# A change to a kernel

A Trainium2 kernel in raw Bass. Each change is traced through the code before it is run; then its result is given, and at the end why.

## The inputs

From the reference program:

~~~python
D_MODEL = 2048
BATCH = 1
SEQ = 256
DEPTH = 2
F32 = jnp.float32
ALPHA = (2.0 * DEPTH) ** 0.25
BETA = (8.0 * DEPTH) ** -0.25
RWKV_HEAD_DIM = 64
RWKV_DIM = D_MODEL // 2
RWKV_HEADS = RWKV_DIM // RWKV_HEAD_DIM
DECAY_LORA = 96
ICL_LORA = 96
GATE_LORA = 256
W_DECAY_SCALE = 0.606531
RWKV_GN_EPS = 64e-5
RWKV_SHIFT_COLS = 3 * RWKV_DIM + DECAY_LORA + ICL_LORA + GATE_LORA
GLA_HEADS = 4
GLA_VDIM = D_MODEL // 2
GLA_KDIM = GLA_VDIM // 2
GLA_DK = GLA_KDIM // GLA_HEADS
GLA_DV = GLA_VDIM // GLA_HEADS
GLA_GATE_LORA = 16
GLA_GATE_NORMALIZER = 16.0
GLA_CHUNK = 64
AB_IN = RWKV_SHIFT_COLS + 2 * GLA_KDIM + GLA_VDIM + GLA_GATE_LORA + GLA_VDIM
AB_OUT = RWKV_DIM + GLA_VDIM
DIFF_HEAD_DIM = 64
DIFF_V_DIM = 2 * DIFF_HEAD_DIM
DIFF_HEADS = D_MODEL // DIFF_V_DIM
DIFF_Q_DIM = DIFF_HEADS * 2 * DIFF_HEAD_DIM
DIFF_VDIM_TOT = DIFF_HEADS * DIFF_V_DIM
Q_BLOCK = 128
ROPE_THETA = 10000.0
D_FF = -(-(8 * D_MODEL) // (3 * 256)) * 256
N_EVEN = (DEPTH + 1) // 2
~~~

The reference program's inputs, by name, type and shape:

~~~text
x: float32 [1, 256, 2048]
c: float32 [1, 2048]
ada_w: float32 [2, 2, 2048, 6144]
ada_b: float32 [2, 2, 6144]
ln_g: float32 [2, 2, 2048]
ln_b: float32 [2, 2, 2048]
ffn_w_in: float32 [2, 2048, 11264]
ffn_w_out: float32 [2, 5632, 2048]
ab_w_in: float32 [1, 2048, 6608]
ab_w_out: float32 [1, 2048, 2048]
rwkv_mu: float32 [1, 3520]
rwkv_w0: float32 [1, 2, 1024]
rwkv_w_up: float32 [1, 2, 96, 1024]
rwkv_a0: float32 [1, 1024]
rwkv_a_up: float32 [1, 96, 1024]
rwkv_g_up: float32 [1, 256, 1024]
rwkv_k_k: float32 [1, 1024]
rwkv_k_a: float32 [1, 1024]
rwkv_r_k: float32 [1, 16, 64]
rwkv_gn_g: float32 [1, 1024]
rwkv_gn_b: float32 [1, 1024]
gla_gate_up: float32 [1, 2, 16, 512]
gla_gate_b: float32 [1, 2, 512]
gla_norm_g: float32 [1, 256]
diff_w_in: float32 [1, 2048, 6144]
diff_w_out: float32 [1, 2048, 2048]
diff_lambda: float32 [1, 4, 64]
diff_subln_g: float32 [1, 128]
~~~

## The kernel

This version passes the check below. Parts that the changes do not touch are left out, as marked.

~~~python
from contextlib import ExitStack
import numpy as np
import concourse.bass as bass
from concourse import mybir
ALU = mybir.AluOpType
ACT = mybir.ActivationFunctionType
F32 = mybir.dt.float32
F32R = mybir.dt.float32r
AX_X = mybir.AxisListType.X
P = 128
D = 2048
SEQ = 256
NT = SEQ // P
KT = D // P
W = 512
# ... lines 16 to 19 left out
RW = D // 2
PAIRS = RW // P
LORA = 96
GATE = 256
Z_WD = 3 * RW
# ... lines 25 to 27 left out
GH = 4
DK = 128
DV = 256
# ... lines 31 to 33 left out
GLORA = 16
# ... lines 35 to 37 left out
CH = 64
NCH = SEQ // CH
# ... lines 40 to 48 left out
T_MU, T_W0, T_A0, T_KK, T_KA, T_RK, T_GNG, T_GNB = 128, 156, 172, 180, 188, 196, 204, 212
T_GB, T_NG, T_SUB, T_C = 220, 228, 230, 231
T_ADA = 247
T_N = T_ADA + 192
# ... lines 53 to 86 left out
def build_trunk(nc, x_in, c_in, ada_w, ada_b, ln_g, ln_b, ffn_w_in, ffn_w_out, ab_w_in, ab_w_out,
# ... lines 88 to 90 left out
    with ExitStack() as ctx:
        def sb(name, shape, dt=F32, stack=ctx):
            return stack.enter_context(nc.sbuf_tensor("s_" + name, shape, dt))
# ... lines 94 to 96 left out
        tab = sb("tab", [P, T_N])
# ... lines 98 to 126 left out
        r2 = ExitStack()
# ... lines 128 to 133 left out
        r2 = ExitStack()
        rows = sb("rows", [P, 4, P], stack=r2)
        r2.close()
        r2 = ExitStack()
# ... lines 138 to 164 left out
        R_yn = sb("R_yn", [P, NCH, CH], stack=r2)
        R_st = sb("R_st", [P, NCH, 6], stack=r2)
        R_mv = sb("R_mv", [P, NCH, 2], stack=r2)
        R_bonus = sb("R_bonus", [P, 3, SEQ], stack=r2)
        R_g = sb("R_g", [P, 4, SEQ], stack=r2)
# ... lines 170 to 178 stand in the diff
        L_pad3 = sb("L_pad3", [P, 760], stack=r2)
# ... lines 180 to 187 left out
        A_on = wide[:, 0:1024].rearrange("p (b i n) -> p b i n", b=2, i=NT)
# ... lines 189 to 194 stand in the diff
        L_S = adawf[:, 1024:2560].rearrange("p (d c n) -> p d c n", d=2, n=DV)
        L_o = adawf[:, 2560:3584].rearrange("p (b i n) -> p b i n", b=2, n=DV)
# ... lines 197 to 203 stand in the diff
        R_up = rawf[:, 6 * NU * P:6 * NU * P + 5 * P].rearrange("p (a n) -> p a n", n=P)
# ... lines 205 to 210 left out
        pa = ctx.enter_context(nc.psum_tensor("pa", [P, 2, W], F32))
        pb = ctx.enter_context(nc.psum_tensor("pb", [P, 2, W], F32))
        py = ctx.enter_context(nc.psum_tensor("py", [P, 2, W], F32))
        pt = ctx.enter_context(nc.psum_tensor("pt", [P, 2, W], F32))
        L1, L2, L3 = py[:, 0], pt[:, 0], pa[:, 0]
        C1, C2 = pb[:, 0], pb[:, 1]
        P1, P2, P3 = py[:, 1], pt[:, 1], pa[:, 1]
        G_gate, G_qk = (P2, P1, P3, P2), (L2, L1, L2, P2)
# ... lines 219 to 225 left out
        eye2 = cst[:, C_I2:C_I2 + CH]
# ... lines 227 to 269 left out
        rk_turned = sem("rk_turned")
# ... lines 271 to 292 left out
        bonus_out = sem("bonus_out")
# ... lines 294 to 297 left out
        tail_done = sem("tail_done")
# ... lines 299 to 305 left out
        gla_in = sem("gla_in")
        head_done = sem("head_done")
        g_logit = sem("g_logit")
# ... lines 309 to 311 left out
        g_x = sem("g_x")
        g_soft = sem("g_soft")
        g_logs = sem("g_logs")
        g_exps = sem("g_exps")
        g_prod = sem("g_prod")
# ... lines 317 to 321 left out
        g_states = sem("g_states")
# ... lines 323 to 373 left out
        s_ready = sem("s_ready")
# ... lines 375 to 379 left out
        def load_unit(sp, c, s, src, width=W, first=False):
# ... lines 381 to 391 left out
        def low(dve, c, s, width=W):
            dve.wait_ge(hi_done, c * 4 + s + 1)
            dve.tensor_tensor(wl[:, s % 2, :, 0:width], raw[:, s, :, 0:width],
                              wh[:, s % 2, :, 0:width].bitcast(F32), ALU.subtract).then_inc(lo_done, 1)
# ... lines 396 to 427 left out
        def cond_step(dve, u):
            part_step(dve, u, u // 2, u % 2, u % 16, u // 16)
        def part_cols(pe, g, bank=None):
# ... lines 431 to 433 left out
            bank = pt[:, 1] if bank is None else bank
# ... lines 435 to 438 left out
        def part_store(dve, g, bank=None):
            bank = pt[:, 1] if bank is None else bank
            dve.wait_ge(ada_cols, g + (FIRST_JOBS + 1))
            dve.tensor_tensor(ada_flat[:, bass.ds(g * 16 + 32, 16)], bank[:, 0:16],
                              tab[:, bass.ds(g * 16 + (T_ADA + 32), 16)], ALU.add).then_inc(ada_out, 1)
        def cond_cols(pe, j, first=False, bank=None):
# ... lines 445 to 447 left out
            bank = pt[:, 1] if bank is None else bank
# ... lines 449 to 452 left out
        def cond_store(dve, j, bank=None):
            bank = pt[:, 1] if bank is None else bank
# ... lines 455 to 457 left out
        def multiply(pe, c, s, lhs, bank, width=W, start=True, stop=True, tile0=None, k0=None,
                     free=None):
# ... lines 460 to 475 left out
        def project(pe, c, n, lhs, done, free, bank, width=W, call=None, between=None, ready=None):
# ... lines 477 to 578 left out
        def gate_pe(pe, n, g, bank, late=False):
# ... lines 580 to 590 left out
        def gate_act(act, n, g, bank):
            act.wait_ge(gate_mm, n * 4 + g + 1)
            act.activation(gate_bc[:, g * W:(g + 1) * W], bank, ACT.Copy, bias=1.0).then_inc(gate_out, 1)
# ... lines 594 to 615 left out
        def end_last(dve, i, bank, free, scale):
            cols = slice(3 * W, 4 * W)
            dve.tensor_tensor(ysum[:, i, cols], bank, gate_bc[:, cols], ALU.mult).then_inc(free, 1)
# ... lines 619 to 650 left out
        def out_sp(sp, c0, wv, first=0):
# ... lines 652 to 682 left out
        def out_pe(pe, c0, n0, n, ready=None, last=None):
            def between(q, s):
                if last is not None and q == 0 and s == 0:
                    last()
                if last is not None and q == 0 and s == 2:
                    pe.wait_ge(head_done, GH)
# ... lines 689 to 715 left out
        def in_act(act, c0, dest):
# ... lines 717 to 726 left out
            act.activation(A_lam[0:1, 258:260], A_lam[0:1, 256:258], ACT.Exp).then_inc(lam_exp, 1)
# ... lines 728 to 863 left out
        def ffn_pe(pe, c0, f, u0, n, p0):
            def turn(g):
                pe.wait_ge(pb_free, g * 2 + 4)
                for k in range(UK):
                    bank = pt[:, 0] if k < 2 else pb[:, 0]
                    for i in range(NT):
                        at = (k % 2) * SEQ + i * P
                        mm = pe.transpose(bank[:, at:at + P], gu[:, i, k * P:(k + 1) * P], ident)
# ... lines 872 to 904 left out
        def vectors():
# ... lines 906 to 908 left out
            yield T_MU + 24, rwkv_mu[0:1, Z_WD:Z_AD]
# ... lines 910 to 916 left out
            yield T_GNG, rwkv_gn_g[0].rearrange("(k p) -> k p", p=P)
# ... lines 918 to 926 left out
        def _(sp):
# ... lines 928 to 948 left out
                        load_part(sp, u, u % 2, parts[group // 3, group % 3, u % 16])
# ... lines 950 to 959 stand in the diff
            out_sp(sp, 13, ab_wo, first=1)
# ... lines 961 to 976 left out
        def _(pool):
# ... lines 978 to 998 left out
            for h in range(GH):
# ... lines 1000 to 1025 left out
        def _(act):
            act.wait_ge(tab_turned, 1)
            act.activation(tab[:], pa[:, 0, 0:T_N], ACT.Copy).then_inc(tab_copied, 1)
            act.wait_ge(tab_copied, 1)
            act.activation(silu_c[:], tab[:, T_C:T_C + KT], ACT.Silu).then_inc(silu_ready, 1)
# ... lines 1031 to 1066 left out
            def z_copy(m):
                act.wait_ge(rk_turned, m + 1)
# ... lines 1069 to 1077 left out
            def decays(m):
# ... lines 1079 to 1081 left out
                for j in range(2):
                    ins = act.activation(R_lw[:, j], P3[:, j * SEQ:(j + 1) * SEQ], ACT.Sigmoid,
                                         bias=tab[:, T_W0 + 8 * j + m:T_W0 + 8 * j + m + 1])
                ins.then_inc(up_act, 1)
            def rates(n):
# ... lines 1087 to 1089 left out
                if n > 3:
                    act.wait_ge(tail_done, n - 3)
                act.activation(R_lw[:, 2], P1[:, 0:SEQ], ACT.Sigmoid, bias=tab[:, T_A0 + n:T_A0 + n + 1])
# ... lines 1093 to 1102 left out
            def norm_exp(n):
                act.activation(R_rn[:], R_rn[:], ACT.Exp, scale=-0.5).then_inc(rn_ready, 1)
            def exps(n):
# ... lines 1106 to 1108 left out
                if n > 2:
                    act.wait_ge(s_ready, 3 * (n - 2))
                act.activation(e1_at, R_cs[:].rearrange("p d (c n) -> p d c n", n=CH), ACT.Exp, scale=-DECAY)
                act.activation(R_e2[:], R_cs[:], ACT.Exp, scale=DECAY)
# ... lines 1113 to 1115 left out
            def turned_ab(t, part):
                act.wait_ge(ab_turned, 2 * t + part + 1)
                bank = (P2, P3)[part]
                act.activation(R_AT[:, t % 2, part * NCH:(part + 1) * NCH].rearrange("p u s n -> p (u s n)"), bank,
# ... lines 1120 to 1141 left out
            def gla_gate_act():
                act.wait_ge(gg_turned, 1)
                act.activation(L_gg[0:GLORA], P1[0:GLORA, 0:SEQ], ACT.Copy).then_inc(gg_ready, 1)
            def gla_exp(pair):
                act.wait_ge(g_x, pair + 1)
                b = L_b[:, 2 * pair:2 * pair + 2]
                act.activation(b, b, ACT.Exp, scale=-1.0)
            def gla_ln(pair):
                b = L_b[:, 2 * pair:2 * pair + 2]
                act.activation(b, b, ACT.Ln, bias=1.0).then_inc(g_soft, 1)
            def gla_qk(h):
                act.wait_ge(g_turned, h + 1)
                if h == 0:
                    act.wait_ge(ab_ready, PAIRS)
# ... lines 1156 to 1171 stand in the diff
            def gla_kdt(h):
                act.wait_ge(g_kdt_done, h + 1)
                act.activation(L_kdt[:, h % 2].rearrange("p d i n -> p (d i n)"), G_kdt, ACT.Copy).then_inc(g_kdt, 1)
# ... lines 1175 to 1182 left out
            def gla_head(h):
                act.wait_ge(g_oT, h + 1)
                for j in range(2):
                    ins = act.activation(xf[:, 8 + 2 * h + j], G_turn[:, j * SEQ:(j + 1) * SEQ], ACT.Identity,
                                         scale=tab[:, T_NG + j:T_NG + j + 1])
                ins.then_inc(head_done, 1)
            def split_high(g):
                if g >= 4:
                    act.wait_ge(head_done, g - 3)
                elif g == 0:
                    act.wait_ge(tail_done, PAIRS)
                act.activation(hth[:, 2 * g:2 * g + 2], xf[:, 2 * g:2 * g + 2], ACT.Copy).then_inc(split_hi, 1)
# ... lines 1195 to 1197 left out
            for t in range(-2, PAIRS + 1):
# ... lines 1199 to 1208 left out
                if chain:
# ... lines 1210 to 1215 stand in the diff
                        load_up(m)
# ... lines 1217 to 1227 left out
                    chain_u(c, 1)
# ... lines 1229 to 1245 stand in the diff
                    norm_exp(n)
# ... lines 1247 to 1252 stand in the diff
                if chain:
                    chain_x(c, 3)
                if lev and t < PAIRS - 1:
# ... lines 1256 to 1261 stand in the diff
                    turned_ab(t, 1)
# ... lines 1263 to 1269 left out
                    turned_ab(t, 1)
# ... lines 1271 to 1285 stand in the diff
                    level_v(n, 0)
# ... lines 1287 to 1289 left out
            for h in range(GH):
# ... lines 1291 to 1305 stand in the diff
            high(act, 13, 1)
            gla_head(GH - 1)
            split_high(7)
# ... lines 1309 to 1326 left out
            def exps(h):
# ... lines 1328 to 1330 left out
                for c in range(2):
                    for i in range(NT):
                        m = 2 * c + i
                        act.activation(A_p[:, h % 2, c, i], at_scores_bank(h, c)[:, i * SEQ:(i + 1) * SEQ], ACT.Exp,
# ... lines 1335 to 1348 left out
            def split_high(m):
                act.wait_ge(at_scaled, 2 * m + 2)
                act.activation(hth[:, 2 * m:2 * m + 2], A_t2[:, m % 2], ACT.Copy).then_inc(at_hi, 1)
            for h in range(-3, DH + 2):
# ... lines 1353 to 1360 left out
                if h - 2 > 0 and h % 2:
                    split_high((h - 3) // 2)
# ... lines 1363 to 1370 left out
        def _(dve):
# ... lines 1372 to 1374 left out
            dve.tensor_scalar(hmu[:], tab[:, T_MU:T_MU + 28], 0.5, None, ALU.mult)
            dve.tensor_scalar(omu[:], tab[:, T_MU:T_MU + 28], -1.0, 1.0, ALU.mult, ALU.add)
            dve.tensor_scalar(neg[:, 0:8], tab[:, T_KK:T_KK + 8], 256.0, None, ALU.mult)
            dve.tensor_scalar(neg[:, 24:32], tab[:, T_KA:T_KA + 8], -1.0, 1.0, ALU.mult, ALU.add)
# ... lines 1379 to 1442 left out
            def clamp(n):
                dve.wait_ge(ss_done, n + 1)
                dve.tensor_scalar(R_rn[:], P3[:, 0:SEQ], 65536e-24, None, ALU.max).then_inc(ss_clamped, 1)
            def keys(n):
                dve.wait_ge(up_act, 2 * n + 2)
                dve.tensor_scalar(R_ks[:], R_lw[:, 2], tab[:, T_KA + n:T_KA + n + 1], neg[:, 24 + n:25 + n], ALU.mult, ALU.add)
# ... lines 1449 to 1451 left out
            def unit_keys(n):
# ... lines 1453 to 1456 left out
                dve.scalar_tensor_tensor(R_rkr[:], R_rk[:, 0], tab[:, T_RK + n:T_RK + n + 1], R_ks[:], ALU.mult, ALU.mult)
# ... lines 1458 to 1473 left out
            def masked(p, part):
                d = part % 2
                mask = cst[:, C_SCORE + d * P:C_SCORE + (d + 1) * P].unsqueeze(1).to_broadcast((P, NCH, P))
                bank = (P2, P3, P2, P1)[part]
                to = R_GA[:, p % 3] if part < 2 else R_GB[:, p % 2]
                dve.wait_ge(scores_done, 4 * p + part + 1)
                dve.tensor_tensor(to[:, d * NCH:(d + 1) * NCH], bank.rearrange("p (c n) -> p c n", n=P), mask,
                                  ALU.mult).then_inc(g_ready, 1)
            def first(n):
# ... lines 1483 to 1488 left out
                dve.tensor_tensor(R_W[:], R_C0[:], eye2.unsqueeze(1).to_broadcast((P, NU, CH)), ALU.add).then_inc(first_ready, 1)
# ... lines 1490 to 1493 left out
            def state(c, i):
                dec = R_dec[:, c % 3, i].unsqueeze(2).to_broadcast((P, 2, CH))
                dve.wait_ge(s_done, 3 * c + i + 1)
                fresh = C2[:, 0:2 * CH].rearrange("p (d n) -> p d n", n=CH)
# ... lines 1498 to 1501 left out
                dve.tensor_tensor(R_S[:, i], fresh, dec, ALU.mult).then_inc(s_ready, 1)
            def bonus(n):
                dve.wait_ge(bonus_done, n + 1)
                dve.tensor_tensor(R_bonus[:, n % 3], C2[:, SEQ:W], R_v[:, n % 2], ALU.mult).then_inc(bonus_out, 1)
# ... lines 1506 to 1514 left out
            def normed(c):
                dve.wait_ge(ys_rstd, c + 1)
                for k in range(NCH):
                    ins = dve.tensor_scalar(R_yn[:, k], R_y[:, k], R_mv[:, k, 0:1], small[:, 24 + k:25 + k],
                                            ALU.subtract, ALU.mult)
# ... lines 1520 to 1526 stand in the diff
                                         ALU.add, ALU.mult).then_inc(tail_done, 1)
            def logits(h):
                dve.wait_ge(g_gate, h + 1)
                for d in range(2):
                    ins = dve.tensor_scalar(L_x[:, h, d], G_gate[h][:, d * SEQ:(d + 1) * SEQ],
                                            tab[:, T_GB + d * GH + h:T_GB + d * GH + h + 1], None, ALU.add)
                ins.then_inc(g_logit, 1)
                dve.drain()
                ins = dve.scalar_tensor_tensor(L_b[:, h], L_x[:, h], -1.0, L_x[:, h], ALU.mult, ALU.max)
                dve.drain()
                if h % 2:
                    ins.then_inc(g_x, 1)
                    x = L_x[:, h - 1:h + 1]
                    dve.tensor_scalar(x, x, 0.0, 1.0 / 16, ALU.min, ALU.mult)
            def logs(pair):
                x, b = L_x[:, 2 * pair:2 * pair + 2], L_b[:, 2 * pair:2 * pair + 2]
                dve.wait_ge(g_soft, pair + 1)
                dve.scalar_tensor_tensor(x, b, -1.0 / 16, x, ALU.mult, ALU.add)
                dve.drain()
                reset = cst[:, C_RESET:C_RESET + SEQ]
                for h in range(2):
                    dve.tensor_tensor_scan(b[:, h, 0], reset, x[:, h, 0], 0.0, ALU.mult, ALU.add)
                    ins = dve.tensor_tensor_scan(b[:, h, 1][:, ::-1], reset, x[:, h, 1][:, ::-1], 0.0, ALU.mult, ALU.add)
                ins.then_inc(g_logs, 1)
            def prods(h):
                dve.wait_ge(g_qk, h + 1)
                dve.wait_ge(g_exps, h + 1)
                if h == 0:
                    dve.wait_ge(v_turned, PAIRS)
                if h >= 2:
# ... lines 1557 to 1565 stand in the diff
                    mask = cst[:, C_GLA + d * P:C_GLA + (d + 1) * P].unsqueeze(1).to_broadcast((P, NT, P))
                    ins = dve.scalar_tensor_tensor(L_att[:, h % 2, d],
# ... lines 1568 to 1570 left out
            def states(h):
                dve.wait_ge(g_kv, h + 1)
                if h:
                    dve.wait_ge(g_o, h)
                for i in range(NCH - 1):
                    for d in range(2):
                        c = i if d == 0 else NCH - 1 - i
                        end = c * CH + (CH - 1 if d == 0 else 0)
# ... lines 1579 to 1585 stand in the diff
                dve.drain().then_inc(g_states, 1)
            def gated(h):
# ... lines 1588 to 1595 left out
            def split_low(g):
                dve.wait_ge(split_hi, g + 1)
                dve.tensor_tensor(htl[:, 2 * g:2 * g + 2], xf[:, 2 * g:2 * g + 2],
                                  hth[:, 2 * g:2 * g + 2].bitcast(F32), ALU.subtract).then_inc(split_lo, 1)
            for t in range(-2, PAIRS + 2):
                c, n, p = t - 1, t + 1, t - 2
                lev, chain, front, tail = 0 <= t < PAIRS, 0 <= c < PAIRS, 0 <= n < PAIRS, 0 <= p < PAIRS
# ... lines 1603 to 1610 stand in the diff
                    normed(p)
                    logits(0)
# ... lines 1613 to 1617 left out
                if tail and not gla:
                    normed(p)
                if lev:
                    level_q(t, 2)
                if gla:
# ... lines 1623 to 1628 left out
                    clamp(n)
                if tail:
# ... lines 1631 to 1643 stand in the diff
                if front:
                    keys(n)
                if chain:
# ... lines 1647 to 1652 stand in the diff
                if lev:
                    level_q(t, 5)
                if front:
# ... lines 1656 to 1690 stand in the diff
            split_low(7)
            out_dve(dve, 13, 13, 0, ahead=2)
# ... lines 1693 to 1697 left out
            for u in range(4, 48):
                low(dve, u // 4 + C_DIFF, u % 4)
                if u < 20:
                    cond_step(dve, 124 + u)
# ... lines 1702 to 1716 left out
            dve.tensor_scalar(small[:, 75:76], tab[:, T_SUB:T_SUB + 1], 1.0 - LAMBDA_INIT, None, ALU.mult)
# ... lines 1718 to 1724 left out
            def split_low(m):
                dve.wait_ge(at_hi, m + 1)
                dve.tensor_tensor(htl[:, 2 * m:2 * m + 2], A_t2[:, m % 2], hth[:, 2 * m:2 * m + 2].bitcast(F32),
                                  ALU.subtract).then_inc(at_done, 1)
# ... lines 1729 to 1735 left out
            def normed(h):
                dve.wait_ge(at_rstd, h + 1)
                for i in range(NT):
                    ins = dve.tensor_scalar(A_on[:, h // 2 % 2, i, h % 2 * P:h % 2 * P + P],
                                            at_out_bank(h)[:, i * P:(i + 1) * P], A_s[:, h % 4, 18 + i:19 + i], None, ALU.mult)
                ins.then_inc(at_on, 1)
# ... lines 1742 to 1752 left out
            for h in range(-2, DH + 3):
                if 0 <= h - 2 < DH:
                    scaled(h - 2)
                if h >= 4 and h % 2 == 0:
                    split_low((h - 4) // 2)
                if 0 <= h + 2 < DH:
                    maxima(h + 2)
                if 0 <= h - 1 < DH:
                    normed(h - 1)
                if 0 <= h + 1 < DH:
                    weights(h + 1)
                if DH <= h < DH + 2:
                    low(dve, C_OUT1, h - DH)
# ... lines 1766 to 1789 left out
        def _(pe):
# ... lines 1791 to 1811 left out
            for j, (a, b) in enumerate(((Z_WD, Z_AD), (Z_AD, Z_GD), (Z_GD, Z_GD + P), (Z_GD + P, Z_Q))):
# ... lines 1813 to 1817 left out
            def two(out_, lhs, rhs, start=False):
                for r in (slice(0, CH), slice(CH, P)):
                    mm = pe.matmul(out_[r], lhs[r], rhs[r], start=start, stop=True, skip_group_check=True)
                return mm
            def unit(bank, u, width=CH):
                return bank[:, u * width:(u + 1) * width]
            def z_turn(m):
# ... lines 1825 to 1829 left out
                for j in range(3):
                    for i in range(NT):
                        bank = P1 if j < 2 else P2
                        at = (j % 2) * SEQ + i * P
                        mm = pe.transpose(bank[:, at:at + P], z[:, i, j * RW + m * P:j * RW + (m + 1) * P], ident)
                mm.then_inc(rk_turned, 1)
            def up_decays(m):
# ... lines 1837 to 1839 left out
                for j in range(2):
                    mm = pe.matmul(P3[:, j * SEQ:(j + 1) * SEQ], R_up[0:LORA, j], R_lora[0:LORA, 0], start=True, stop=True)
# ... lines 1842 to 1848 left out
            def head_sums(n, c):
                if n < PAIRS:
                    pe.wait_ge(up_act, 2 * n + 1)
                else:
                    pe.wait_ge(g_ready, 4 * PAIRS - 2)
                    pe.wait_ge(abt_ready, 2 * min(n - 1, PAIRS))
                if c >= 0:
# ... lines 1856 to 1863 stand in the diff
                    pe.matmul(P3[:, 0:SEQ], heads1, R_sq[:], start=True, stop=True).then_inc(ss_done, 1)
            def scores(p, part):
# ... lines 1866 to 1881 left out
                bank = (P2, P3, P2, P1)[part]
                for k in range(NCH):
                    u = d * NCH + k
                    mm = two(unit(bank, k, P), R_AB[p % 2][:, u, part // 2], R_KR[:, p % 3, u], start=(k == 0))
                mm.then_inc(scores_done, 1)
            def turn_ab(t, part):
                pe.wait_ge(g_ready, 4 * t + 3)
                if part:
                    if t + 1 < PAIRS:
                        pe.wait_ge(ss_clamped, t + 2)
                    if t > 1:
                        pe.wait_ge(tail_done, t - 1)
                bank = (P2, P3)[part]
                for k in range(NCH):
                    for a in range(2):
                        mm = two(unit(bank, 2 * k + a), R_AB[t % 2][:, part * NCH + k, a], eye2, start=(k == 0 and a == 0))
                mm.then_inc(ab_turned, 1)
            def turn_v(t):
                pe.wait_ge(g_ready, 4 * t + 4)
                for k in range(NCH):
                    mm = two(unit(P1, k), R_v[:, t % 2, k * CH:(k + 1) * CH], eye2, start=(k == 0))
                mm.then_inc(v_turned, 1)
            def first(n):
# ... lines 1905 to 1907 left out
                for u in range(NU):
                    mm = two(unit(L2, u), R_W[:, u], eye2, start=(u == 0))
# ... lines 1910 to 1912 left out
                for u in range(NU):
                    two(unit(L3, u), eye2, R_W[:, u], start=(u == 0))
            def level_q(t, lv):
                pe.wait_ge(vc_ready, 5 * t + lv)
                for u in range(NU):
                    mm = two(unit(L1, u), R_GA[:, t % 3, u, 0:CH], R_V[:, u], start=(u == 0))
                mm.then_inc(q_done, 1)
            def level_v(t, lv):
# ... lines 1921 to 1923 left out
                for u in range(NU):
                    mm = two(unit(L2, u), R_W[:, u], R_Q[:, u])
                mm.then_inc(v_done, 1)
            def level_w(t, lv):
# ... lines 1928 to 1930 left out
                for u in range(NU):
                    mm = two(unit(L3, u), R_Q[:, u], R_W[:, u])
# ... lines 1933 to 1935 left out
            def chain_x(c, i):
# ... lines 1937 to 1941 left out
                for d, k, u in chunks(i):
                    mm = two(unit(C1, d), R_GB[:, c % 2, u, 0:CH], R_VV[:, c % 2, k], start=(d == 0))
                if i:
                    pe.wait_ge(s_ready, 3 * c + i)
# ... lines 1946 to 1955 left out
            def chain_s(c, i):
                if i == 0:
                    pe.wait_ge(abt_ready, 2 * c + 2)
                    pe.wait_ge(bonus_out, min(c + 2, PAIRS))
                pe.wait_ge(u_ready, 4 * c + i + 1)
                for d, k, u in chunks(i):
                    two(unit(C2, d), R_AT[:, c % 2, u, 1], R_VV[:, c % 2, k], start=(d == 0))
                    mm = two(unit(C2, d), R_AT[:, c % 2, u, 0], R_U[:, u])
                mm.then_inc(s_done, 1)
            def outputs(c):
                pe.wait_ge(u_ready, 4 * c + 4)
                for i in range(NCH):
                    for d, k, u in chunks(i):
                        o = unit(C1, NCH + k)
                        two(o, R_GB[:, c % 2, u, CH:P], R_VV[:, c % 2, k], start=(i == 0 and d == 0))
                        mm = two(o, R_GA[:, c % 3, u, CH:P], R_U[:, u])
                        if i:
                            mm = two(o, R_KR[:, c % 3, u, CH:P], R_S[:, i - 1, d])
                mm.then_inc(y_done, 1)
            def bonus(n):
                pe.wait_ge(q_ready, n + 1)
                if n > 1:
                    pe.wait_ge(s_ready, 3 * (n - 1))
                pe.matmul(C2[:, SEQ:W], heads1, R_rkr[:], start=True, stop=True).then_inc(bonus_done, 1)
            def gla_low():
                pe.wait_ge(uv_ready, PAIRS - 1)
                for i in range(NT):
                    mm = pe.transpose(P1[0:GLORA, i * P:(i + 1) * P], z[:, i, Z_GG:Z_OG], ident)
                mm.then_inc(gg_turned, 1)
            def gla_gate(h):
                if h == 0:
                    pe.wait_ge(gg_ready, 1)
                    pe.wait_ge(gla_in, 16)
# ... lines 1989 to 1991 left out
                elif h == 3:
                    pe.wait_ge(g_logit, 1)
                for d in range(2):
                    mm = pe.matmul(G_gate[h][:, d * SEQ:(d + 1) * SEQ], L_up[0:GLORA, d, h * DK:(h + 1) * DK],
                                   L_gg[0:GLORA], start=True, stop=True)
                mm.then_inc(g_gate, 1)
            def gla_turn(h):
# ... lines 1999 to 2006 left out
                for j in range(2):
                    for i in range(NT):
                        at = Z_Q + (j * GH + h) * DK
                        mm = pe.transpose(G_qk[h][:, j * SEQ + i * P:j * SEQ + (i + 1) * P], z[:, i, at:at + DK], ident)
                mm.then_inc(g_turned, 1)
            def gla_scores(h):
                pe.wait_ge(g_prod, h + 1)
                if h:
                    pe.wait_ge(g_attm, h)
                else:
                    pe.wait_ge(g_qk, 2)
                for d in range(2):
                    for i in range(NT):
                        ts_ = slice(i * P, (i + 1) * P)
                        mm = pe.matmul(G_att[:, (d * NT + i) * P:(d * NT + i + 1) * P], L_kb[:, h % 2, d, ts_],
                                       L_qb[:, h % 2, d, ts_], start=True, stop=True)
                mm.then_inc(g_att, 1)
            def gla_turn_k(h):
                if h:
                    pe.wait_ge(g_states, h)
                else:
                    pe.wait_ge(wc_ready, 5 * PAIRS)
                for d in range(2):
                    for i in range(NT):
                        mm = pe.transpose(G_kdt[:, (d * NT + i) * P:(d * NT + i + 1) * P],
                                          L_kd[:, h % 2, d, i * P:(i + 1) * P], ident)
                mm.then_inc(g_kdt_done, 1)
# ... lines 2034 to 2041 stand in the diff
                    at = Z_V + h * DV
                    mm = pe.matmul(bank, L_kdt[r, h % 2, d, c // 2], z[r, c // 2, at:at + DV], start=True, stop=True)
                mm.then_inc(g_kv, 1)
            def gla_inner(h):
                pe.wait_ge(g_attm, h + 1)
                if h == 0:
                    pe.wait_ge(uv_ready, PAIRS)
                elif h == 1:
                    pe.wait_ge(y_ready, PAIRS)
                else:
                    pe.wait_ge(g_on, h - 1)
                at = Z_V + h * DV
                for i in range(NT):
                    for d in range(2):
                        pe.matmul(G_out[h % 2][:, i * DV:(i + 1) * DV], L_att[:, h % 2, d, i], z[:, i, at:at + DV],
                                  start=(i == 0 and d == 0), stop=True, skip_group_check=True)
            def gla_cross(h):
                pe.wait_ge(g_states, h + 1)
                for d in range(2):
                    for i in range(1, NCH):
                        c = i if d == 0 else NCH - 1 - i
                        mm = pe.matmul(G_out[h % 2][c % 2 * CH:c % 2 * CH + CH, c // 2 * DV:c // 2 * DV + DV],
                                       L_qb[:, h % 2, d, c * CH:(c + 1) * CH], L_S[:, d, i - 1], start=False, stop=True,
                                       skip_group_check=True)
                mm.then_inc(g_o, 1)
# ... lines 2067 to 2073 stand in the diff
                    for i in range(NT):
# ... lines 2075 to 2077 left out
            for t in range(-2, PAIRS + 1):
                gla = t == PAIRS - 1
# ... lines 2080 to 2085 left out
                if gla:
# ... lines 2087 to 2099 left out
                if gla:
# ... lines 2101 to 2105 left out
                if lev and not gla:
# ... lines 2107 to 2111 left out
                if n >= 0 and not gla:
                    head_sums(n, t - 2)
# ... lines 2114 to 2119 left out
                if gla:
                    gla_gate(3)
                    pe.wait_ge(g_logit, 3)
                    head_sums(n, t - 2)
                if chain:
                    chain_s(c, 1)
                if lev and not gla:
                    scores(t, 3)
                if lev:
# ... lines 2129 to 2134 stand in the diff
                    level_v(t, 3)
                if chain:
# ... lines 2137 to 2139 left out
                if gla:
                    pe.wait_ge(g_logit, GH)
# ... lines 2142 to 2145 left out
                if lev and not gla:
# ... lines 2147 to 2150 left out
                    chain_x(c, 3)
                if lev and not gla:
# ... lines 2153 to 2163 stand in the diff
                    turn_ab(t, 0)
# ... lines 2165 to 2173 left out
                if gla:
# ... lines 2175 to 2180 left out
                if m < PAIRS:
                    z_turn(m)
# ... lines 2183 to 2202 stand in the diff
            pe.sem_inc(pb_free, 2)
# ... lines 2204 to 2270 left out
INPUTS = ["x", "c", "ada_w", "ada_b", "ln_g", "ln_b", "ffn_w_in", "ffn_w_out", "ab_w_in", "ab_w_out",
          "rwkv_mu", "rwkv_w0", "rwkv_w_up", "rwkv_a0", "rwkv_a_up", "rwkv_g_up", "rwkv_k_k", "rwkv_k_a",
          "rwkv_r_k", "rwkv_gn_g", "rwkv_gn_b", "gla_gate_up", "gla_gate_b", "gla_norm_g",
# ... lines 2274 to 2289 left out
~~~

## The check

Each version is built for the chip and then run in the instruction-level simulator with its race detector on. The run must end, and the outputs must be finite and agree with the reference within bounds. A version can fail by a data race, a semaphore race, a deadlock, NaN or inf, wrong values, a read of memory that it has not written, or a refusal by the build. The simulator fills memory that was never written with NaN and refuses most reads of bytes that still belong to an earlier tile.

## Change 1, to the kernel above

~~~diff
--- before.py
+++ after.py
@@ -170,9 +170,7 @@
         R_dec = sb("R_dec", [P, 3, NCH, 2], stack=r2)
         r2.close()
         r2 = ExitStack()
-        L_up = sb("L_up", [P, 2, GH * DK], stack=r2)
-        L_gg = sb("L_gg", [P, SEQ], stack=r2)
-        L_pad = sb("L_pad", [P, 768], stack=r2)
+        L_e3 = sb("L_e3", [P, GH, 2, SEQ], stack=r2)
         L_qb = sb("L_qb", [P, 2, 2, SEQ], stack=r2)
         L_pad2 = sb("L_pad2", [P, 264], stack=r2)
         L_qk = sb("L_qk", [P, GH, 2, SEQ], stack=r2)
@@ -189,6 +187,8 @@
         A_t2 = wide[:, 1024:2048].rearrange("p (b h t) -> p b h t", b=2, h=2)
         L_x = z[:, 0, 0:GH * 2 * SEQ].rearrange("p (h d t) -> p h d t", d=2, t=SEQ)
         L_b = z[:, 1, 0:GH * 2 * SEQ].rearrange("p (h d t) -> p h d t", d=2, t=SEQ)
+        L_gg = L_e3[:, 2, 0]
+        L_up = z[:, 0, GH * 2 * SEQ:Z_WD].rearrange("p (d n) -> p d n", d=2)
         L_kb = z[:, 0, GH * 2 * SEQ:Z_WD].rearrange("p (b d t) -> p b d t", b=2, t=SEQ)
         L_kd = z[:, 1, GH * 2 * SEQ:Z_WD].rearrange("p (b d t) -> p b d t", b=2, t=SEQ)
         L_att = adawf[:, 0:1024].rearrange("p (b d i n) -> p b d i n", b=2, d=2, n=P)
@@ -197,7 +197,7 @@
         L_sq = adawf[:, 3584:4096].rearrange("p (i n) -> p i n", n=DV)
         A_lam = hold[:, NT * 3 * D:NT * 3 * D + 4 * 64 + 8]
         A_tmp = htmp[:].rearrange("p a b t -> p (a b t)").rearrange("p (m n f) -> p m n f", m=2, f=32)
-        L_e1, L_e3 = L_x[:, 0:2], L_x[:, 2:4]
+        L_e1 = L_x
         rawf = raw[:].rearrange("p a k w -> p (a k w)")
         R_KR = rawf[:, 0:3 * NU * P].rearrange("p (b u n) -> p b u n", b=3, n=P)
         R_GA = rawf[:, 3 * NU * P:6 * NU * P].rearrange("p (b u n) -> p b u n", b=3, n=P)
@@ -950,10 +950,11 @@
             for s in range(4):
                 load_unit(sp, 12, s, ab_w[s, :, :, 12 * W:Z], LASTW)
             for u in range(32, 48):
+                if u == 45:
+                    sp.wait_ge(rk_turned, PAIRS)
+                    sp.dma_start(L_up[0:GLORA], gla_gate_up[0].rearrange("a r n -> r a n")).then_inc(gla_in, 16)
                 load_part(sp, u, u % 2, parts[1, 1, u - 32])
             ab_wo = ab_w_out[0].rearrange("(s i p) n -> s p i n", p=P, i=UK)
-            sp.wait_ge(bonus_out, PAIRS)
-            sp.dma_start(L_up[0:GLORA], gla_gate_up[0].rearrange("a r n -> r a n")).then_inc(gla_in, 16)
             sp.wait_ge(tail_done, PAIRS)
             for s in range(4):
                 load_unit(sp, 13, s, ab_wo[s, :, :, 0:W])
@@ -1156,16 +1157,12 @@
                 act.activation(L_qk[:, h].rearrange("p j t -> p (j t)"), G_qk[h], ACT.Copy).then_inc(g_qk, 1)
             def gla_exps(h):
                 act.wait_ge(g_logs, h // 2 + 1)
-                if h < 2:
-                    act.wait_ge(g_logs, 2)
-                if h >= 2:
-                    act.wait_ge(g_prod, h - 1)
-                    act.wait_ge(g_states, h - 1)
-                act.activation(L_e1[:, h % 2], L_b[:, h], ACT.Exp)
+                act.wait_ge(g_logit, GH)
+                act.activation(L_e1[:, h], L_b[:, h], ACT.Exp)
                 for d in range(2):
                     for c in range(NCH):
                         end = c * CH + (CH - 1 if d == 0 else 0)
-                        act.activation(L_e3[:, h % 2, d, c * CH:(c + 1) * CH], L_b[:, h, d, c * CH:(c + 1) * CH], ACT.Exp,
+                        act.activation(L_e3[:, h, d, c * CH:(c + 1) * CH], L_b[:, h, d, c * CH:(c + 1) * CH], ACT.Exp,
                                        scale=-1.0, bias=L_b[:, h, d, end:end + 1])
                 act.drain()
                 act.activation(L_b[:, h], L_b[:, h], ACT.Exp, scale=-1.0).then_inc(g_exps, 1)
@@ -1210,6 +1207,7 @@
                     chain_u(c, 0)
                 if t == PAIRS:
                     gla_qk(3)
+                    gla_exps(0)
                 if front:
                     rates(n)
                     if m < PAIRS:
@@ -1229,17 +1227,17 @@
                 if t == PAIRS - 1:
                     out_gate(1)
                 if t == PAIRS:
-                    gla_exps(0)
+                    gla_exps(1)
                 if lev:
                     level_w(t, 2)
-                if t == PAIRS - 1:
-                    gla_exp(0)
                 if front:
                     norm_ln(n)
                 if chain:
                     chain_x(c, 2)
                 if lev:
                     level_v(t, 3)
+                if t == PAIRS:
+                    gla_kdt(0)
                 if chain:
                     chain_u(c, 2)
                 if front:
@@ -1247,6 +1245,7 @@
                 if lev:
                     level_w(t, 3)
                 if t == PAIRS - 1:
+                    gla_exp(0)
                     gla_exp(1)
                 if front:
                     exps(n)
@@ -1256,6 +1255,8 @@
                     turned_ab(t, 0)
                 if lev:
                     level_v(t, 4)
+                if t == PAIRS - 1:
+                    gla_ln(0)
                 if chain:
                     chain_u(c, 3)
                 if lev and t < PAIRS - 1:
@@ -1271,15 +1272,15 @@
                 if lev:
                     level_w(t, 5)
                 if t == PAIRS - 1:
+                    gla_ln(1)
                     gla_qk(0)
                     gla_qk(1)
-                    gla_ln(0)
-                    gla_ln(1)
                 if t == PAIRS:
-                    gla_kdt(0)
-                    gla_exps(1)
+                    gla_exps(2)
                 if chain:
                     output(c)
+                if t == PAIRS:
+                    gla_exps(3)
                 if m < PAIRS:
                     z_copy(m)
                 if front:
@@ -1291,15 +1292,14 @@
                 gla_squares(h)
                 if h + 1 < GH:
                     gla_kdt(h + 1)
-                if h + 2 < GH:
-                    gla_exps(h + 2)
                 if h:
                     gla_head(h - 1)
-                if h < 2:
-                    split_high(2 * h)
-                    split_high(2 * h + 1)
-                if h == 2:
+                if h and h < GH - 1:
+                    split_high(2 * h - 2)
+                    split_high(2 * h - 1)
+                if h == GH - 2:
                     split_high(4)
+                    act.wait_ge(g_prod, GH)
                     high(act, 13, 0)
             split_high(5)
             split_high(6)
@@ -1520,7 +1520,7 @@
                 ins.then_inc(ybd_ready, 1)
             def finish(c):
                 dve.wait_ge(yt_done, c + 1)
-                dve.scalar_tensor_tensor(R_bonus[:, c % 3], P3[:, SEQ:W], tab[:, T_GNG + c:T_GNG + c + 1], R_bonus[:, c % 3],
+                dve.scalar_tensor_tensor(R_bonus[:, c % 3], (C2 if c == PAIRS - 1 else P3)[:, SEQ:W], tab[:, T_GNG + c:T_GNG + c + 1], R_bonus[:, c % 3],
                                          ALU.mult, ALU.add)
                 dve.drain()
                 dve.scalar_tensor_tensor(xf[:, c], R_bonus[:, c % 3], tab[:, T_GNB + c:T_GNB + c + 1], R_g[:, c % 4],
@@ -1557,9 +1557,9 @@
                     dve.wait_ge(g_o, h - 1)
                 q2 = L_qk[:, h, 0:1].to_broadcast((P, 2, SEQ))
                 k2 = L_qk[:, h, 1:2].to_broadcast((P, 2, SEQ))
-                dve.scalar_tensor_tensor(L_qb[:, h % 2], q2, float(DK) ** -0.5, L_e1[:, h % 2], ALU.mult, ALU.mult)
+                dve.scalar_tensor_tensor(L_qb[:, h % 2], q2, float(DK) ** -0.5, L_e1[:, h], ALU.mult, ALU.mult)
                 dve.tensor_tensor(L_kb[:, h % 2], k2, L_b[:, h], ALU.mult)
-                dve.tensor_tensor(L_kd[:, h % 2], k2, L_e3[:, h % 2], ALU.mult).then_inc(g_prod, 1)
+                dve.tensor_tensor(L_kd[:, h % 2], k2, L_e3[:, h], ALU.mult).then_inc(g_prod, 1)
             def attended(h):
                 dve.wait_ge(g_att, h + 1)
                 for d in range(2):
@@ -1579,7 +1579,7 @@
                         if i == 0:
                             dve.tensor_copy(L_S[:, d, 0], G_kv[d, c])
                         else:
-                            dve.scalar_tensor_tensor(L_S[:, d, i], L_S[:, d, i - 1], L_e1[:, h % 2, d, end:end + 1],
+                            dve.scalar_tensor_tensor(L_S[:, d, i], L_S[:, d, i - 1], L_e1[:, h, d, end:end + 1],
                                                      G_kv[d, c], ALU.mult, ALU.add)
                     if i < NCH - 2:
                         dve.drain()
@@ -1603,8 +1603,6 @@
                 gla = t == PAIRS - 1
                 if t > PAIRS:
                     break
-                if t == PAIRS:
-                    logs(0)
                 if lev:
                     level_q(t, 1)
                 if gla:
@@ -1631,13 +1629,14 @@
                     finish(p)
                 if lev and not gla:
                     masked(t, 2)
+                if t == PAIRS:
+                    prods(0)
                 if chain and not gla:
                     state(c, 1)
-                if t == PAIRS:
-                    logs(1)
                 if lev:
                     level_q(t, 3)
                 if gla:
+                    cond_step(dve, 32 + 2 * t)
                     masked(t, 2)
                 if lev:
                     masked(t, 3)
@@ -1647,6 +1646,8 @@
                     state(c, 2)
                 if lev:
                     level_q(t, 4)
+                if gla:
+                    cond_step(dve, 33 + 2 * t)
                 if front:
                     unit_keys(n)
                     factors(n)
@@ -1656,35 +1657,39 @@
                     masked(n, 0)
                     masked(n, 1)
                     first(n)
-                if lev:
+                if lev and not gla:
                     cond_step(dve, 32 + 2 * t)
+                if gla:
+                    logs(0)
+                    logs(1)
                 if front:
                     bonus(n)
                 if t == PAIRS:
-                    prods(0)
                     attended(0)
                     prods(1)
+                    states(0)
                 if chain:
                     moments(c)
-                if lev:
+                if lev and not gla:
                     cond_step(dve, 33 + 2 * t)
             for h in range(GH):
-                states(h)
-                if h == 0:
-                    normed(PAIRS - 1)
+                if h:
+                    states(h)
+                if h == 1:
+                    finish(PAIRS - 1)
+                if h == GH - 1:
+                    low(dve, 13, 0)
                 if h + 1 < GH:
                     attended(h + 1)
                 if h == 0:
-                    finish(PAIRS - 1)
+                    normed(PAIRS - 1)
                 if h + 2 < GH:
                     prods(h + 2)
+                if h == GH - 2:
+                    for g in range(4):
+                        split_low(g)
                 gated(h)
-                if h < 2:
-                    split_low(2 * h)
-                    split_low(2 * h + 1)
-                if h == 2:
-                    split_low(4)
-                    low(dve, 13, 0)
+            split_low(4)
             split_low(5)
             split_low(6)
             low(dve, 13, 1)
@@ -1856,8 +1861,12 @@
                     pe.wait_ge(ybd_ready, c + 1)
                     if c:
                         pe.wait_ge(tail_done, c)
+                    bank = P3
+                    if c == PAIRS - 1:
+                        pe.wait_ge(s_ready, 3 * PAIRS)
+                        bank = C2
                     for k in range(NCH):
-                        mm = two(P3[:, SEQ + k * CH:SEQ + (k + 1) * CH], R_yn[:, k], eye2, start=(k == 0))
+                        mm = two(bank[:, SEQ + k * CH:SEQ + (k + 1) * CH], R_yn[:, k], eye2, start=(k == 0))
                     mm.then_inc(yt_done, 1)
                 if n < PAIRS:
                     pe.wait_ge(sq_ready, n + 1)
@@ -2034,8 +2043,7 @@
             def gla_kv(h):
                 if h == 0:
                     pe.wait_ge(g_qk, GH)
-                if h < 2:
-                    pe.wait_ge(tail_done, PAIRS - 1 + h)
+                    pe.wait_ge(tail_done, PAIRS - 1)
                 pe.wait_ge(g_kdt, h + 1)
                 for (d, c), bank in G_kv.items():
                     r = slice(c % 2 * CH, c % 2 * CH + CH)
@@ -2067,7 +2075,7 @@
             def gla_turn_out(h):
                 pe.wait_ge(g_on, h + 1)
                 if h == 0:
-                    pe.wait_ge(s_ready, 3 * PAIRS)
+                    pe.wait_ge(tail_done, PAIRS)
                 else:
                     pe.wait_ge(head_done, h)
                 for j in range(2):
@@ -2129,6 +2137,9 @@
                     level_q(t, 3)
                 if chain:
                     chain_x(c, 2)
+                if t == PAIRS:
+                    gla_scores(0)
+                    gla_turn_k(0)
                 if lev and not gla:
                     turn_ab(t, 0)
                 if lev:
@@ -2153,11 +2164,12 @@
                     turn_v(t)
                 if lev:
                     level_v(t, 4)
+                if t == PAIRS:
+                    gla_kv(0)
                 if chain:
                     chain_u(c, 3)
                 if t == PAIRS:
-                    gla_scores(0)
-                    gla_turn_k(0)
+                    gla_inner(0)
                 if lev:
                     level_w(t, 4)
                 if gla:
@@ -2183,20 +2195,20 @@
                     up_decays(m)
                 if front:
                     first(n)
-            gla_kv(0)
             for h in range(GH):
-                gla_inner(h)
+                if h:
+                    gla_inner(h)
                 if h + 1 < GH:
                     gla_scores(h + 1)
                 gla_cross(h)
-                if h == 0:
-                    head_sums(PAIRS + 2, PAIRS - 1)
                 if h + 1 < GH:
                     gla_turn_k(h + 1)
                 if h:
                     gla_turn_out(h - 1)
                 if h + 1 < GH:
                     gla_kv(h + 1)
+                if h == 0:
+                    head_sums(PAIRS + 2, PAIRS - 1)
             pe.wait_ge(tail_done, PAIRS)
             out_pe(pe, 13, 13, 0, ready=split_lo, last=lambda: gla_turn_out(GH - 1))
             part_cols(pe, 2)
~~~

### Trace

1. Hunks in order.
 - Layout: `L_up` (1024 floats), `L_gg` (256) and `L_pad` (768) give way to `L_e3` (4·2·256 = 2048). `L_gg` becomes `L_e3[:, 2, 0]`, and `L_up` moves to z row 0, columns 2048:3072 (same bytes as `L_kb`). `L_e1` becomes all of `L_x`.
 - SP: the `L_up` DMA moves to u == 45 behind `rk_turned`.
 - ACT: `gla_exps` loses its waits on g_prod and g_states; exp, ln, kdt and exps calls move; splits move; a `g_prod` wait is added.
 - DVE: `finish(7)` reads C2; `logs` moves to t = 7; `prods(0)`, `states(0)`, `normed`, `finish`, splits and `low` move.
 - PE: `head_sums` writes C2 for c = 7; the waits of `gla_kv` and `gla_turn_out` change; scores and turn_k of head 0 move earlier in t = 8, kv and inner of head 0 move into t = 8.

2. Space: 1024 + 256 + 768 = 2048 floats, so later stack addresses stay put. `L_gg` starts at float 2·512 = 1024, its old place.

3. Is z free when the `L_up` DMA lands? `z_turn` reads columns 0:3072 over m = 0..7 and increments `rk_turned`, so `sp.wait_ge(rk_turned, PAIRS)` covers the last reader. Does that wait hold up parts 45 to 47 in a cycle? With t running from -2, eight turns end before t = 7, while parts 46 and 47 are consumed by DVE at t = 7. The definition of `m` is left out, but nothing printed makes a turn wait for step 45. `gla_gate(0)` waits `gla_in` 16, one DMA's full count.

4. `L_kb` overwrites `L_up`. Could `prods(0)` run while a gate matmul still reads it? `gla_exps(0)` has `act.wait_ge(g_logit, GH)`, each logit waited for its `g_gate`, and `prods` waits `g_exps`. The same chain protects `L_gg` from `gla_exps(2)`.

5. `L_e1[:, h]` overwrites `L_x[:, h]`. Its last readers are the scans in `logs(h // 2)`, and `act.wait_ge(g_logs, h // 2 + 1)` matches that pair. Each head now has its own e1 and e3, so the removed `g_prod` and `g_states` waits guarded a slot reuse that is gone. `states(h)` uses `L_e1[:, h]`, already waited for through `prods(h)`.

6. Which earlier R tiles lie under `L_e3` floats 1280:2048, formerly pad? Lines 138 to 164 are left out. What is visible: all four exps follow `g_logs` from DVE at t = 7, after that queue has passed `bonus(7)` at t = 6, so the former `bonus_out` guard still holds for the old `L_up` bytes. The pad part stays unshown, as do the bytes under `L_kdt`, now written earlier.

7. ACT at t = 7: `gla_exp(0)`, `gla_exp(1)`, then `chain_x(c, 3)`, `level_v(t, 4)`, `gla_ln(0)`. The ln reads what the exp wrote with no printed wait or drain between. Is that a same-engine hazard? The kernel waits on its own ACT semaphores elsewhere (`tab_copied`, `head_done`) and drains in `gla_exps`. Here other instructions stand between, over identical in-place patterns. At t = -1 `norm_ln(0)` directly precedes `norm_exp(0)`, whose body has no wait, though `norm_ln` is left out. ACT is strict FIFO by the Trainium skill's PSUM page, but its Vector engine page reports a stale ScalarE accumulator operand without a semaphore. The bodies of `level_v` and `chain_x` are hidden, so this remains a risk and not a shown failure.

8. Deadlock at t = 7. DVE `logs(1)` needs `gla_ln(1)`, behind ACT `level_w(t, 5)`; DVE has passed `level_q(t, 5)` by then. `gla_exp(1)` stands where it stood, and `gla_exp(0)` moved next to it. No cycle appears.

9. Deadlock at t = 8. DVE `prods(0)` needs `g_exps` 1; ACT issues it after `gla_qk(3)`, needing logs already done. Then `state(c, 1)` releases PE `chain_x(c, 2)`; PE goes on to `gla_scores(0)` (g_prod 1, g_qk 2) and `gla_turn_k(0)`. ACT `gla_kdt(0)` sits after its `chain_x(c, 2)`, matching PE. `gla_kv(0)` needs g_qk 4, tail_done 7 and g_kdt 1; `finish(6)` precedes `prods(0)` on DVE. `attended(0)`, `prods(1)` and `states(0)` follow `state(c, 2)` and need only g_att 1, g_qk 2, g_exps 2 and g_kv 1. `gla_inner(0)` needs g_attm 1. It flows.

10. C2 for c = 7. Does the transpose collide with the last state? `pe.wait_ge(s_ready, 3 * PAIRS)` is 24, after DVE read the last fresh state. `start=(k == 0)` clears the bank's bits, but nothing accumulates there any longer. `gla_turn_out(0)` formerly waited s_ready 24, which fits its bank being C2; it now waits tail_done 8, and `finish(7)` reads C2 before that count. P3 no longer receives the c = 7 transpose, so the old tail_done 8 wait in `gla_kv(1)` is not needed for P3. The `G_kv` and `G_turn` definitions are left out.

11. Tail loop, h = 0. PE: scores(1) (g_prod 2, g_attm 1), cross(0) (g_states 1), turn_k(1), kv(1), then `head_sums(10, 7)` on ybd_ready 8. DVE: attended(1), normed(7), prods(2), gated(0), with no wait on yt_done. At h = 1 DVE runs states(1) (g_kv 2), then finish(7) (yt_done 8); PE turn_out(0) then finds tail_done 8.

12. h = 2: DVE `split_low(0..3)` precedes `gated(2)` and needs split_hi 4, which ACT posts after squares(2), kdt(3) and gla_head(1). gla_head(1) needs g_on 2 from gated(1), already issued; turn_k(3) needs g_states 3, already issued. By its name squares(2) feeds gated(2), though its body is left out. `act.wait_ge(g_prod, GH)` is met by prods(3) at h = 1.

13. h = 3: `low(dve, 13, 0)` needs `high(act, 13, 0)`, issued at ACT h = 2, with no printed need of gated(3). Splits still count 0 to 7 in order on both engines, and `split_high(4)` finds head_done 1.

14. Weighing: buffers, counts and moved waits agree, and no cycle was found. The riskiest new access is the exp-to-ln pair on ACT, followed by the `L_e3` overlay on former pad; neither is settled by printed lines. The riskiest that closes is the C2 reuse, closed by `pe.wait_ge(s_ready, 3 * PAIRS)` and `pe.wait_ge(tail_done, PAIRS)`. The forecast is a pass, with a data race as the likeliest alternative.

Verdict before the run: it passes the check (chance of passing: 64 in 100).

### Result

The version failed with a data race.

~~~text
RaceCondition: Single-core race (core 0)
READ(s_z) without proper synchronization with prior op WRITE(s_z) which is Activation instruction #422, but this READ is only synchronized with Activation instructions through #421.
Prior Instruction I-2283 : ACT Activation wait:S[g_x]>=1 out=[dt.float32@s_z_set+6608:[[13216, 128], [1, 1024]]] in=[dt.float32@s_z_set+6608:[[13216, 128], [1, 1024]], 0, -1, 0] func=ActivationFunctionType.Exp 
Current Instruction I-2290 : ACT Activation out=[dt.float32@s_z_set+6608:[[13216, 128], [1, 1024]]] in=[dt.float32@s_z_set+6608:[[13216, 128], [1, 1024]], 1, 1, 0] func=ActivationFunctionType.Ln  update:S[g_soft]++1
~~~

## Trying a fix

Step 7 found it: I-2283 (#422) is `gla_exp(0)`'s Exp, I-2290 the Ln of the moved `gla_ln(0)`, both on `L_b` pair 0 at `s_z_set+6608`; ACT is synchronized only through #421. `gla_ln` must supply completion; a drain there covers both pairs.

~~~diff
--- before.py
+++ after.py
@@ -1149,4 +1149,5 @@
                 act.activation(b, b, ACT.Exp, scale=-1.0)
             def gla_ln(pair):
+                act.drain()
                 b = L_b[:, 2 * pair:2 * pair + 2]
                 act.activation(b, b, ACT.Ln, bias=1.0).then_inc(g_soft, 1)
~~~

`act.drain()` lets the Exp writes finish before either Ln reads them, as the drain in `gla_exps` does before its in-place write. It waits for no other engine and changes no count or address, so it adds no cycle. The remaining risk is a fault that this race hid: `L_e3` over the former pad, or head 0's tiles and banks, used earlier at t = 8, whose old users stand partly in left-out lines. A pass remains somewhat likelier. Chance of passing: 70 in 100.

The patched version passed the check.

The pass confirms that a drain between the Exp and the Ln satisfies the detector; the patched version was not run on a chip. It cures the fault but orders more than needed: both `gla_exp` calls precede `gla_ln(0)`, so its drain covers both pairs, and the second, before `gla_ln(1)`, adds only a stop for the ACT work issued between. No wait on another engine and no part of the change is given up.

## Why change 1 failed

The detector's message shows that program order on ACT does not order a read after a write; completion must be established by a drain, or by a wait that depends on the writer or on a later ACT compute instruction. The message counts ACT as synchronized "through #421", one instruction short of the Exp. In the passing order `gla_exp(0)` came right after `level_w(t, 2)` and `gla_ln(0)` after `level_w(t, 5)`, so later ACT results had likely gone through other engines and come back.

The chip is unclear. The Trainium skill's Vector engine page reports a stale ScalarE accumulator operand without a semaphore, but one intervening DVE op removed the measured cases.

The trace in hindsight. Step 7 went wrong in its weighing. It found the exact pair, "The ln reads what the exp wrote with no printed wait or drain between", and then filed it as "a risk and not a shown failure". It took comfort from intervening instructions, in-place patterns and a strict FIFO. None of the three establishes completion. `norm_ln` before `norm_exp` was no precedent either, as the body of `norm_ln` is left out.

The printed code pointed the other way. `gla_exp` has no `then_inc`, `gla_ln` has no wait, and `gla_exp(1)` waits on `g_x`, which DVE raises without needing `gla_exp(0)`. The kernel itself guards a same-engine pair: `tab_copied` is raised and waited for on ACT. The step also did not compare the old distance, several levels, with the new one.

Step 14 ranked the pair as the riskiest access and named a data race as the alternative, yet forecast a pass. Its second worry, the `L_e3` overlay on former pad, raised nothing in the check of the patched version.

To carry over. When a change moves a ScalarE reader closer to the ScalarE instruction that writes its input, look for a drain, or a wait that depends on the completion of that writer or of a later ScalarE compute instruction. Queue order and unrelated instructions in between do not satisfy this checker.
